# A change to a kernel

A Trainium2 kernel in raw Bass. Each change is traced through the code before it is run; then its result is given, and at the end why.

## The inputs

From the reference program:

~~~python
D_MODEL = 1024
BATCH = 1
SEQ = 256
DEPTH = 2
CHUNK = 64
EPS = 1e-6
ROPE_BASE = 10000.0
RET_HEADS = 4
RET_DIM = 128
RET_VDIM = 128
ATT_HEADS = 8
ATT_DIM = 64
ATT_LEFT_CHUNKS = 8
REL_CLIP = 128
REL_SIZE = CHUNK - 1 + REL_CLIP + 1
SB_HEADS = 16
SB_DIM = 64
SB_BLOCK = 128
N_EXPERTS = 16
N_GROUPS = 4
TOP_K = 2
D_EXPERT = 512
N_EVEN = (DEPTH + 1) // 2
N_ODD = DEPTH // 2
RET_W = RET_HEADS * RET_DIM
RET_VW = RET_HEADS * RET_VDIM
ATT_W = ATT_HEADS * ATT_DIM
EVEN_IN = 2 * RET_W + 2 * RET_VW + 3 * ATT_W
EVEN_MIX = RET_VW + ATT_W
EVEN_SPLITS = (RET_W, 2 * RET_W, 2 * RET_W + RET_VW, 2 * RET_W + 2 * RET_VW,
               2 * RET_W + 2 * RET_VW + ATT_W, 2 * RET_W + 2 * RET_VW + 2 * ATT_W)
SB_W = SB_HEADS * SB_DIM
ODD_IN = 3 * SB_W
HEAD_DIM = 64
ROPE_DIM = HEAD_DIM // 4
ROPE_THETA = 500000.0
Q_BLOCK = 128
FOX_HEADS = D_MODEL // (2 * HEAD_DIM)
NSA_HEADS = D_MODEL // (2 * HEAD_DIM)
NSA_KV_GROUPS = 2
NSA_HPG = NSA_HEADS // NSA_KV_GROUPS
def setup_inputs(seed=0):
    out = dict(first_inputs(seed))
    for name, value in second_inputs(seed + 1).items():
        if name != "x":
            out[name + "_2"] = value
    return out
def setup_inputs(seed=0):
    import zlib
    import numpy as np
    out = dict(_drawn_inputs(seed))
    spreads = {}
    factors = {'att_q_norm_g': 8.0,
     'att_k_norm_g': 3.837,
     'ev_cmp_pos_k_2': 29.431,
     'ev_cmp_pos_v_2': 4.089,
     'od_lambda_2': 8.0,
     'od_subln_g_2': 64.0,
     'att_rel_bias': 3.241}
    for name, (base, spread) in spreads.items():
        noise = np.random.default_rng([zlib.crc32(name.encode()), seed]).standard_normal(out[name].shape)
        drawn = base * np.exp(spread * noise) if base else spread * noise
        out[name] = __import__('jax').numpy.asarray(drawn.astype(out[name].dtype))
    for name, factor in factors.items():
        out[name] = (out[name] * factor).astype(out[name].dtype)
    return out
~~~

## The kernel

This version passes the check below. Parts that the changes do not touch are left out, as marked.

~~~python
import concourse.bass as bass
from concourse import mybir
from contextlib import ExitStack
import numpy as np
F32 = mybir.dt.float32
F32R = mybir.dt.float32r
I32 = mybir.dt.int32
ALU = mybir.AluOpType
ACT = mybir.ActivationFunctionType
AX = mybir.AxisListType
S, D = 256, 1024
TB = S // 128
KD = D // 128
CHUNK = 64
RET_HEADS, RET_DIM = 4, 128
ATT_HEADS = 8
HD = 64
EXPERTS, GROUPS, PER_GROUP, D_EXP = 16, 4, 4, 512
D_FF = 2816
EVEN_IN, ODD_IN, EV_IN, OD_IN = 3584, 3072, 2848, 3072
# ... lines 21 to 23 left out
RING = 3
TILE = 2048
SPLITS = 3
# ... lines 27 to 29 left out
FFN_STEPS = D_FF // FFN_STEP
PASSES = GROUPS
# ... lines 32 to 34 left out
MEM_ORDER = [("k", 0), ("v", 0), ("v", 1), ("k", 1)]
EVEN_ORDER = [0, 1, 4, 5, 2, 6, 3]
PASS_TILES = 6 * PER_GROUP
EV_ORDER = [3, 4, 5, 0, 1, 2]
class Count:
    def __init__(self, sem, at=0):
        self.sem, self.at, self.n = sem, at, 0
    def up(self):
        self.n += 1
        return self.sem, 1
    def now(self):
        return self.sem, self.at + self.n
class Plan:
    def __init__(self):
        self.tiles, self.chunks, self.turns, self.splits = [], [], {}, []
# ... lines 50 to 54 left out
    def tile(self, user="pe", split=True):
# ... lines 56 to 59 left out
            t["order"] = self.pe_tiles
# ... lines 61 to 73 left out
            ready = ("weights_used", self.tiles[tile]["order"] + 1)
# ... lines 75 to 78 left out
        self.chunks.append(dict(q=len(self.chunks), tile=tile, ready=ready, evac=evac, done=self.evac[evac]))
        return len(self.chunks) - 1
    def turn(self, name, items):
        self.turns[name] = (self.n_turns, items)
        self.n_turns += items
def make_plan():
    p = Plan()
    st = {"ada": [], "mem": []}
# ... lines 87 to 97 left out
    def ada(count):
        for _ in range(count):
            j = len(st["ada"])
            st["ada"].append(p.tiles_of(2, user="sum" if j in SUMMED else "ada"))
# ... lines 102 to 104 left out
    def mem():
        st["mem"].append(p.tile(user="mem"))
# ... lines 107 to 117 left out
    for l in range(2):
        p.turn(f"mem{l}", KD)
    p.turn("a0h1", KD)
    for j in range(7):
        group("even_in", "act")
        ada(ADA_EVEN.count(j))
    ada(ADA_A0)
    for j in range(2):
# ... lines 126 to 132 stand in the diff
        group("odd_in", "act", then=mem if j == 1 else lambda: None)
        ada(1 <= j <= ADA_ODD)
# ... lines 135 to 141 stand in the diff
            st["cmp"] = p.tiles_of(2, split=False)
        group("ev_in", "act", min(512, EV_IN - 512 * j))
    p.turn("b0sparse", 8)
    p.turn("b0forget", 8)
    proj("ev_out", D, "dve")
    mem()
# ... lines 148 to 159 left out
def build(nc, a, out):
    plan, st = make_plan()
    tiles, chunks, turns = plan.tiles, plan.chunks, plan.turns
    ctx = ExitStack()
    with ctx:
# ... lines 165 to 176 left out
        X = sb("x_state", [128, TB, D])
        NB = sb("normed", [128, TB, D])
        PR = sb("projected", [128, TB * EVEN_IN])
        QK = sb("qk_features", [128, 16, S])
        AUX = sb("aux", [128, 3072])
# ... lines 182 to 186 left out
        CS = sb("constants", [128, a["consts"].shape[1]])
        GM = sb("feature_gains", [128, 12, KD])
        MOD = sb("modulation", [128, 2, 48])
        SCL = sb("gain_times_scale", [128, 4, KD])
# ... lines 191 to 195 left out
        RW = sb("router_w", [128, KD, EXPERTS])
        RB = sb("router_b", [128, EXPERTS])
        SCR = sb("scratch", [128, 8, 384])
        ST = sb("small", [128, 320])
        VAR = sb("variance", [128, 32])
        ROOT = sb("root", [128, 32])
        RSD = sb("reciprocal_root", [128, 32])
        SS = sb("square_sums", [128, 8])
        PART = sb("partial_variance", [128, 4])
        EPS_ = sb("epsilon", [128, 1])
# ... lines 206 to 219 left out
        ident, ones = CS[:, 0:128], CS[:, 256:384]
        before = CS[:, 128:256]
        strict = CS[:, 128:512]
        upto = CS[:, 512:640]
        after = CS[:, 640:768]
# ... lines 225 to 236 left out
        bias = AUX[:, :].rearrange("p (h n) -> p h n", h=ATT_HEADS)
        HT = QK[:, 0:8, :]
# ... lines 239 to 246 left out
        PS = ctx.enter_context(nc.psum_tensor("banks", [128, 8, 512], F32))
        B = [PS[:, i, :] for i in range(8)]
# ... lines 249 to 254 left out
        high_ready, split_ready = sem("weights_high_ready"), sem("weights_split")
        features_high, features_split = sem("features_high_ready"), sem("features_split")
        feature_turned, ffn_rows = sem("feature_transposed"), sem("ffn_rows_ready")
        weights_used = sem("weights_used")
        chunk_ready = sem("chunk_ready")
        by_name = {"weights_used": weights_used, "chunk_ready": chunk_ready}
        copied = {"act": sem("chunk_taken_by_act"), "dve": sem("chunk_taken_by_dve")}
        ada_used, ada_copied, ada_summed = sem("ada_weights_used"), sem("ada_strips_copied"), sem("ada_summed")
        mem_used, mem_taken = sem("mem_weights_used"), sem("mem_keys_values_taken")
        mod_ready = sem("mod_in_psum")
        mod_taken = sem("mod_taken")
        c_loaded = sem("c_and_a_chunk_loaded")
        turned = sem("transposed")
        turn_taken = [sem("transposed_taken_by_act"), sem("transposed_taken_by_dve")]
# ... lines 269 to 273 left out
        squares = sem("squares_summed")
        var_ready, root_ready, normed = sem("variance_ready"), sem("root_ready"), sem("normed")
        x_ready, consts_made = sem("x_ready"), sem("constants_made")
# ... lines 277 to 296 left out
        scales_ready, gains_loaded, b1_mixed = sem("scales_ready"), sem("gains_loaded"), sem("b1_mixed")
        ask_act, told_act = sem("asked_of_act"), sem("done_by_act")
        plan_ready = sem("routing_ready")
        router_ready = sem("router_products")
# ... lines 301 to 305 left out
        NAMES = ["silu", "hidden", "turned", "turned_high", "turned_split", "y_high", "y_taken", "scattered", "multiplied", "added",
                 "used"]
        moe = {n: sem("moe_" + n) for n in NAMES[:-1]}
# ... lines 309 to 323 left out
        rows_high, rows_by_vector = sem("token_rows_high"), sem("token_rows_by_vector")
        PRR, SCRR, AUXR, NBR = [rounded(name, n) for name, n in (("projected", 5632), ("scratch", 3072), ("aux", 3072),
                                                                 ("normed", TB * D))]
        YH = PRR[:, 0:4096]
        YL = [SCRR[:, 0:2048], AUXR[:, 0:2048]]
        NH = [SCRR[:, 2048:3072], AUXR[:, 2048:3072]]
        NL = [NBR[:, tb * D:(tb + 1) * D] for tb in range(TB)]
        CHOSEN = PRR[:, 4096:4352].rearrange("p (t n) -> p t n", t=TB)
        SEL = CHOSEN.bitcast(F32)
# ... lines 333 to 338 stand in the diff
        FUS = [PR[:, 1536 + 256 * i:1792 + 256 * i] for i in range(2)]
        HHL = PARTS[:, 0:4096].rearrange("p (i k n) -> p k i n", i=2, k=KD)
        FHH, FHL = PARTS[:, 4096:4608], PARTS[:, 4608:5120]
        def slot(n):
            return W[:, n % RING, :]
# ... lines 344 to 352 left out
            s = tiles[n]["split"]
            return [ap.rearrange("p (k n) -> p k n", k=k) for ap in (high(s), low(s))]
        HIGH_AHEAD, LOW_AHEAD = {"a0": (4, 5), "b0": ()}, {"a0": (4, 6), "b0": ()}
        PASS_ORDER = [("g", 0), ("u", 0), ("g", 1), ("u", 1), ("d", 0), ("g", 2), ("u", 2), ("d", 1),
# ... lines 357 to 382 left out
        class Pairs:
# ... lines 384 to 398 left out
            def item(self, i, P):
                name = self.name
                kind, p, b = name[:2], i, 0
# ... lines 402 to 476 left out
        def _(eng):
# ... lines 478 to 490 left out
            def load(n, src):
                for i in range(2):
                    free(n, i)
                    load_half(n, i, src)
# ... lines 495 to 498 left out
            def ada(count=1):
# ... lines 500 to 509 left out
                eng.wait_ge(weights_used, tiles[plan.splits[s]]["order"] + 1)
# ... lines 511 to 513 left out
            def mem():
                kind, l = MEM_ORDER[loaded_mems[0]]
                load(st["mem"][loaded_mems[0]], a[{"k": "ca_wk_2", "v": "ca_wv_2"}[kind]][l])
                loaded_mems[0] += 1
            def stream(name, w):
                for j, (ts, _) in enumerate(st[name]):
                    group(ts, w[j])
            mats = {"g": "exp_w_gate", "u": "exp_w_up", "d": "exp_w_down"}
            def expert_source(l, kind, group, e, half):
                w = a[mats[kind]][l].rearrange("(g e) i x p n -> g e i x p n", e=PER_GROUP)
                return w[group, e, half]
# ... lines 525 to 542 stand in the diff
                eng.wait_ge(plan_ready, 2 * l + 1)
                over = eng.value_load(FLAG[0:1, 0:1], min_val=0, max_val=1)
                group = eng.value_load(FLAG[0:1, 1:2], min_val=0, max_val=GROUPS - 1)
                with eng.If(over == 1):
                    eng.wait_ge(split_ready, 2 * (tiles[base + PASSES * PASS_TILES + SPLITS - 1]["split"] + 1))
                    for i, (kind, e) in enumerate(PASS_ORDER):
                        for half in range(2):
                            n = 2 * i + half
                            if n >= RING:
                                eng.wait_ge(ovf[l]["used"], n - RING + 1)
# ... lines 553 to 556 left out
            def feed_forward(l):
                base = st[f"ffn{l}"]
# ... lines 559 to 563 left out
                first_split = tiles[base]["split"]
                if tiles[base - 1]["user"] == "mem":
                    eng.wait_ge(mem_used, tiles[base - 1]["order"] + 1)
                with eng.Fori(0, (FFN_STEPS - 1) // 2) as it:
                    for j in range(6):
                        n = base + 2 + j
                        src = source(j % 3, it * 2 + 1 + j // 3)
# ... lines 571 to 627 left out
        def _(eng):
# ... lines 629 to 636 left out
                eng.wait_ge(split_ready, 2 * (tiles[n]["split"] + 1))
# ... lines 638 to 652 left out
            def stay_busy(bank, count):
                for _ in range(count):
                    eng.matmul(B[bank][:, :], FILL[:, :], FILL[:, :].unsqueeze(1).to_broadcast([128, 4, 128]),
                               start=True, stop=True, skip_group_check=True)
            def turn(name, source, busy=()):
                first, items = turns[name]
                for i in range(items):
                    x = first + i
                    if i >= 4 and busy:
                        stay_busy(4, busy[i - 4])
                    if x >= 4:
                        eng.wait_ge(turn_taken[x % 2], (x - 4) // 2 + 1)
                    for tb in range(TB):
                        mm = eng.transpose(B[x % 4][:, tb * 128:(tb + 1) * 128], source(i, tb), ident)
                    mm.then_inc(*trn.up())
            def turns_taken(name):
                first, items = turns[name]
                for e in range(2):
                    eng.wait_ge(turn_taken[e], (first + items) // 2)
# ... lines 672 to 719 left out
                              (high(tiles[t]["split"])[:, 0:4 * n], low(tiles[t]["split"])[:, 0:4 * n])]
# ... lines 721 to 730 left out
            def project(name, width=lambda j: 512, between=lambda j: None, fresh=None, halfway=lambda j: None):
                for j, (ts, qs) in enumerate(st[name]):
                    group(ts, qs, width(j), None if j else fresh, lambda: halfway(j))
                    between(j)
            def ada_part(j, i, bank):
                if j in IN_SPLITS:
                    n = IN_SPLITS.index(j)
                    if i == 0:
                        eng.wait_ge(chunk_loaded[n], 16 + 32)
                    w = (IN_HIGH, IN_LOW)[i][:, (len(st["even_in"]) * 2 - 3 + n) % SPLITS, :]
                else:
                    t = st["ada"][j][i]
                    loaded(t)
                    w = slot(t)
                w = w.rearrange("p (k n) -> p k n", k=4)
                for k in range(4):
                    mm = eng.matmul(B[bank][32 * k:32 * (k + 1), :], CF[:, 4 * i + k:4 * i + k + 1].to_broadcast([128, 32]),
                                    w[:, k, :], start=i == 0, stop=i == 1, skip_group_check=True)
                mm.then_inc(ada_used, 1)
            def ada_parts(j, bank):
                for i in range(2):
                    ada_part(j, i, bank)
            def modulate(j, bank, after=0, at=0):
                acc, bank = ACC[j % 2], B[bank]
                if j in SUMMED:
                    column = ones[:, 0:1]
                    eng.wait_ge(ada_summed, 2 * (tiles[st["ada"][j][1]]["order"] + 1))
                else:
                    column = one_in_32
                    eng.wait_ge(ada_copied, STRIPS.index(j) + 1)
                if after:
                    eng.wait_ge(mod_taken, after)
                if (j % 12) // 2 in (2, 5):
                    mm = eng.matmul(bank[:, :], column.to_broadcast([128, 128]), acc, start=True, stop=True)
                else:
                    for i in range(4):
                        mm = eng.matmul(bank[:, at + i:at + i + 1], acc[:, i * 128:(i + 1) * 128], column,
                                        start=True, stop=True)
                mm.then_inc(mod_ready, 1)
# ... lines 770 to 785 left out
            def turn_normed(name, busy=()):
                normed_n[0] += 1
                eng.wait_ge(normed, normed_n[0])
                turn(name, lambda i, tb: NB[:, tb, i * 128:(i + 1) * 128], busy)
# ... lines 790 to 978 left out
            def scatter(m, taken, sources):
                for c in range(4):
                    h, tb = c // 2, c % 2
                    backs = [BACK[:, back * S + tb * 128:back * S + (tb + 1) * 128] for back, _ in sources]
                    for i, (_, y) in enumerate(sources):
                        eng.matmul(B[4 + c][:, :], backs[i], YH[:, y * D + h * 512:y * D + (h + 1) * 512],
                                   start=i == 0, stop=False)
                    if c == 0:
                        eng.wait_ge(m["y_taken"], taken)
                    for i, (_, y) in enumerate(sources):
# ... lines 989 to 1001 stand in the diff
                eng.matmul(B[7][:, 4:8], ones, hot[:, 0, :], start=True, stop=False)
                eng.matmul(B[7][:, 4:8], before, hot[:, 1, :], start=False, stop=True)
                eng.matmul(B[7][:, 8:12], ones, hot[:, 0, :], start=True, stop=False)
                eng.matmul(B[7][:, 8:12], ones, hot[:, 1, :], start=False, stop=True).then_inc(router_ready, 1)
# ... lines 1006 to 1013 stand in the diff
                combine_weights()
                stay_busy(0, 6)
                eng.wait_ge(mod_taken, 16 + 8 * l)
                first_split = tiles[base]["split"]
                with eng.Fori(0, PASSES) as p:
                    def wait_tile(i):
                        eng.wait_ge(split_ready, p * 2 * PASS_TILES + 2 * (first_split + i + 1))
                        return high(first_split + i), low(first_split + i)
                    experts_pass(moe, p + PASSES * l, p + 5 * l, wait_tile, False)
# ... lines 1023 to 1118 left out
                            mm.then_inc(feature_turned, 2)
                    features_wait(RET_HEADS)
# ... lines 1121 to 1134 stand in the diff
            turn_normed("a1h1", (2, 2, 2, 2))
            def in_odd(j):
                if 2 <= j:
                    modulate(14 + j, 2 + j % 2, 13 + j)
# ... lines 1139 to 1142 left out
            eng.wait_ge(mod_taken, 20)
            P1 = pview(ODD_IN)
            eng.wait_ge(copied["act"], chunks[st["odd_in"][-1][1][-1]]["done"])
# ... lines 1146 to 1148 left out
            def stick_scores(t):
# ... lines 1150 to 1152 left out
                for to, keys, asks in ((slice(0, 256), slice(0, 128), slice(0, 256)),
                                       (slice(256, 384), slice(128, 256), slice(128, 256))):
                    for e in range(2):
                        rows = slice(HD * e, HD * (e + 1))
# ... lines 1157 to 1160 left out
            for t in range(STICKS + 2):
# ... lines 1162 to 1173 left out
                if t >= 2:
# ... lines 1175 to 1180 left out
                    for e in range(2):
                        h, rows = 2 * (t - 2) + e, slice(HD * e, HD * (e + 1))
                        v = [P1[:, jb, 2048 + HD * h:2048 + HD * (h + 1)] for jb in range(TB)]
                        eng.matmul(B[6][rows, 0:256], v[0], A[:, e, 0:256], start=True, stop=False)
                        mm = eng.matmul(B[6][rows, 128:256], v[1], A[:, e, 256:384], start=False, stop=True)
                    mm.then_inc(stick_valued, 1)
                if t in (2, 4, 6, 8):
                    modulate(19 + t // 2, 7, 19 + t // 2)
# ... lines 1189 to 1198 stand in the diff
            HC = ST[:, 0:60]
            def sparse_source(i, tb):
# ... lines 1201 to 1297 left out
                s0, f0 = tiles[base]["split"], FFN_STEPS * l
# ... lines 1299 to 1364 left out
        def _(eng):
# ... lines 1366 to 1375 left out
            def splits(end):
                while at_split[0] < end:
                    s = at_split[0]
                    at_split[0] += 1
                    t = tiles[plan.splits[s]]
                    for i in range(2):
                        eng.wait_ge(w_loaded[t["slot"]][i], t["loaded"])
                        if s >= SPLITS and i == 0:
                            eng.wait_ge(weights_used, tiles[plan.splits[s - SPLITS]]["order"] + 1)
                        eng.activation(half_of(high(s), i, t["size"]), half_of(slot(t["n"]), i, t["size"]), ACT.Copy)\
                           .then_inc(high_ready, 1)
# ... lines 1387 to 1391 left out
            def take_turned(name, dst, affine=None, split=False):
                first, items = turns[name]
                for i in range(items):
                    x = first + i
                    if x % 2 == 0:
                        eng.wait_ge(turned, x + 1)
                        if affine is None or affine(i) is None:
                            ins = eng.activation(dst(i), B[x % 4][:, 0:S], ACT.Copy)
                        else:
                            g, s = affine(i)
                            if s is None:
                                ins = eng.activation(dst(i), B[x % 4][:, 0:S], ACT.Copy, scale=g)
                            else:
                                ins = eng.activation(dst(i), B[x % 4][:, 0:S], ACT.Identity, scale=g, bias=s)
                        ins.then_inc(turn_taken[0], 1)
                    if split and i % 2 == 1:
                        high_features(i - 1, 2, (x + 1) // 2)
# ... lines 1409 to 1423 left out
                    last = min(end, tiles[ts[1]]["split"] + 3)
# ... lines 1425 to 1428 left out
            sq, warmed = [0], [0]
            def warm(function):
                warmed[0] += 1
                eng.activation(WARM[:, warmed[0] - 1:warmed[0]], EPS_[:, :], function)
            def square(dst, src, at):
                sq[0] += 1
                eng.activation(dst, src, ACT.Square, accum_out=SS[:, at:at + 1]).then_inc(squares, 1)
# ... lines 1436 to 1442 left out
            def norm_x(n):
                warm(ACT.Sqrt)
                for tb in range(TB):
                    if n:
                        eng.wait_ge(x_ready, 2 * n - 1 + tb)
                    elif tb == 0:
                        eng.wait_ge(x_loaded, 16)
                    square(NB[:, tb, :], X[:, tb, :], tb)
                    if n:
                        eng.wait_ge(squares, sq[0])
                        eng.activation(ROOT[:, tb:tb + 1], SS[:, tb:tb + 1], ACT.Sqrt, scale=1.0 / D, bias=EPS_[:, :])\
                           .then_inc(root_ready, 1)
# ... lines 1455 to 1460 stand in the diff
                eng.wait_ge(squares, sq[0])
                eng.activation(ROOT[:, to:to + 1], SS[:, sums:sums + 1], ACT.Sqrt, scale=1.0 / D,
                               bias=PART[:, part:part + 1]).then_inc(root_ready, 1)
            def norm_rows(places):
                seen = set()
                for i, (bank, h, tb, ready) in enumerate(places):
# ... lines 1467 to 1487 left out
            def norm_project(name, done):
                qs = [(q, j, tb) for j, (_, pair_) in enumerate(st[name]) for tb, q in enumerate(pair_)]
                warm(ACT.Sqrt)
                for j, (ts, _) in enumerate(st[name]):
                    splits(tiles[ts[1]]["split"] + 3)
                norm_rows(chunk_places(qs))
                norm_new_x(done)
            def await_ask():
                asked[0] += 1
                eng.wait_ge(ask_act, asked[0])
# ... lines 1498 to 1568 left out
            def experts_pass(m, P, G, l, y, used_at, high_at, exact):
# ... lines 1570 to 1615 left out
                eng.wait_ge(m["used"], used_at(2 * PLACE["d", 3] + 1))
                for h in range(2):
# ... lines 1618 to 1636 stand in the diff
                        for x in range(2):
                            eng.wait_ge(w_loaded[t["slot"]][x], t["loaded"] + p * (16 * PASS_TILES // RING))
                            if x == 0:
                                eng.wait_ge(weights_used, p * PASS_TILES + (t["order"] - SPLITS + 1))
                            eng.activation(half_of(high(t["split"]), x), half_of(slot(t["n"]), x), ACT.Copy)\
# ... lines 1642 to 1648 left out
            def feature(i):
                return HT[:, i, :]
            def copy_ada(j, bank):
                eng.wait_ge(ada_used, 2 * (STRIPS.index(j) + 1))
                eng.activation(ACC[j % 2], B[bank][:, :], ACT.Copy).then_inc(ada_copied, 1)
            def take_mem(m, halves):
                kind, l = MEM_ORDER[m]
# ... lines 1656 to 1679 left out
            end = tiles[st["even_in"][-1][0][1]]["split"] + 1
# ... lines 1681 to 1686 left out
                last = min(end, tiles[ts[1]]["split"] + 3)
# ... lines 1688 to 1711 left out
            def in_a0(t):
# ... lines 1713 to 1718 left out
                if t <= 3:
                    copy_ada(10 + t, 6)
                if t == 3:
                    eng.wait_ge(ada_used, 2 * (STRIPS.index(IN_SPLITS[-1]) + 1))
            copy_ada(9, 6)
            attention(Pairs("a0", P0), HIGH_AHEAD["a0"], in_a0)
# ... lines 1725 to 1737 stand in the diff
            take_project("odd_in", lambda j, tb: P1[:, tb, j * 512:(j + 1) * 512],
                         tiles[st["odd_in"][-1][0][1]]["split"] + 1)
            take_turned("a1qk", lambda i: QK[:, i, :], lambda i: (HD ** -0.5, None) if i < 8 else None)
            eng.preload_act_table_set("natural_log_exp_and_others")
            for t in range(STICKS + 3):
                if t < STICKS:
                    eng.wait_ge(stick_scored, t + 1)
                    g = stick_logs_at(t)
                    eng.activation(g, stick_banks(t), ACT.Abs).then_inc(*done.up())
                    eng.wait_ge(*done.now())
                    eng.activation(g, g, ACT.Exp, scale=-1.0).then_inc(*done.up())
                    eng.wait_ge(*done.now())
                    eng.activation(g, g, ACT.Ln, bias=1.0).then_inc(stick_log, 1)
# ... lines 1751 to 1755 left out
                if 2 <= t < STICKS + 2:
                    eng.wait_ge(stick_valued, t - 1)
                    eng.activation(HH[:, t - 2, :], B[6][:, 0:S], ACT.Copy).then_inc(stick_high, 1)
# ... lines 1759 to 1767 stand in the diff
            P2 = pview(EV_IN)
            first_split = tiles[st["ev_in"][0][0][0]]["split"]
            for j, (ts, qs) in enumerate(st["ev_in"]):
                lo = 512 * EV_ORDER[j]
                splits(first_split + (4, 6, 8, 10, 11, 12)[j])
                if j == 4:
                    eng.wait_ge(gates_summed, 1)
                    eng.activation(CT, B[2][:, 0:S], ACT.Copy).then_inc(gates_copied, 1)
                if j == 5:
                    eng.wait_ge(cmp_dve, 4)
                    eng.activation(ST[:, 60:120], ST[:, 60:120], ACT.Tanh, scale=0.7978845608028654).then_inc(cmp_act, 1)
# ... lines 1779 to 1797 left out
            for e in range(2):
                rows = slice(HD * e, HD * (e + 1))
# ... lines 1800 to 1810 left out
                s = tiles[st[f"caq{l}"][0]]["split"]
# ... lines 1812 to 1820 left out
            def feed_forward(l):
# ... lines 1822 to 1824 left out
                splits(tiles[st[f"caq{l}"][0]]["split"] + 5)
                base, f0 = tiles[st[f"ffn{l}"]], FFN_STEPS * l
# ... lines 1827 to 1859 left out
                end = tiles[st[f"ffn{l}"] + 3 * FFN_STEPS - 1]["order"] + 1
# ... lines 1861 to 1885 left out
        def _(eng):
            vec = Count(vec_done)
            V = eng.tensor_tensor
            told, roots, sqn = [0], [0], [0]
            def settle():
                eng.wait_ge(*vec.now())
# ... lines 1892 to 1894 left out
            def wide(ap, *shape):
                return ap.to_broadcast(list(shape))
# ... lines 1897 to 1900 left out
            def splits(end):
                while at_split[0] < end:
                    s = at_split[0]
                    at_split[0] += 1
                    n = plan.splits[s]
                    for i in range(2):
                        eng.wait_ge(high_ready, 2 * s + i + 1)
                        low_half(s, n, i, tiles[n]["size"])
# ... lines 1909 to 1912 left out
            def take_turned(name, dst, affine=None, split=False):
# ... lines 1914 to 1937 left out
            def normalise(src):
# ... lines 1939 to 1942 left out
                ins.then_inc(normed, 1)
            def norm_x():
                sqn[0] += TB
                for tb in range(TB):
                    roots[0] += 1
                    eng.wait_ge(root_ready, roots[0])
                    eng.reciprocal(RSD[:, tb:tb + 1], ROOT[:, tb:tb + 1]).then_inc(*vec.up())
# ... lines 1950 to 1963 stand in the diff
                        tmp = PR[:, (q % 4) * 512:(q % 4 + 1) * 512]
                        V(tmp, B[4 + q % 4][:, :], GB[:, gate, j * 512:(j + 1) * 512], ALU.mult).then_inc(copied["dve"], 1)
# ... lines 1966 to 1971 stand in the diff
            taken = copied["dve"]
            def low_parts(count, gain=None, first=0):
# ... lines 1974 to 1990 left out
            def add_normed(gain, places, done, new=True):
                seen = set()
                for i, (bank, h, tb) in enumerate(places):
# ... lines 1994 to 1997 left out
                    to = slice(h * 512, (h + 1) * 512)
                    V(NB[:, tb, to], B[bank][:, :], GB[:, gain, to], ALU.mult).then_inc(taken, 1)
                    if tb in seen:
# ... lines 2001 to 2005 left out
                        for x in range(2):
                            to = slice(x * 512, (x + 1) * 512)
# ... lines 2008 to 2026 left out
                splits(tiles[st[name][1][0][1]]["split"] + 3)
# ... lines 2028 to 2119 left out
            def copy_ada(j, bank):
                eng.wait_ge(ada_used, 2 * (STRIPS.index(j) + 1))
                eng.tensor_copy(ACC[j % 2], B[bank][:, :]).then_inc(ada_copied, 1)
# ... lines 2123 to 2128 left out
                    acc, t = ACC[j % 2], tiles[st["ada"][j][k // 4]]
# ... lines 2130 to 2144 left out
            def ada_take(j, bank, at=0):
                l, i = j // 12, j % 12
                if i == 4:
                    eng.wait_ge(gates_loaded, 16 * (l + 1))
                eng.wait_ge(mod_ready, j + 1)
                bank, to = B[bank], MOD[:, l, 4 * i:4 * i + 4]
                ada_taken[0] += 1
                if i // 2 in (2, 5):
                    g = GB[:, int(i // 2 == 5), (i % 2) * 512:(i % 2 + 1) * 512]
                    V(g, bank[:, :], g, ALU.add).then_inc(mod_taken, 1)
                else:
                    V(to, bank[:, at:at + 4], ABF[:, l, 4 * i:4 * i + 4], ALU.add).then_inc(mod_taken, 1)
                if i in (3, 9):
                    n = 2 * l + i // 6
                    eng.wait_ge(mod_taken, ada_taken[0])
                    at = 8 + 24 * (i // 6)
                    eng.scalar_tensor_tensor(out=SCL[:, n, :], in0=MOD[:, l, at:at + 8], scalar=1.0, in1=GM[:, n, :],
                                             op0=ALU.add, op1=ALU.mult).then_inc(scales_ready, 1)
            def route(l):
# ... lines 2164 to 2193 left out
                V(hot, mark, wide(gid.unsqueeze(2), 128, TB, GROUPS), ALU.is_equal).then_inc(groups_chosen, 1)
                base, rest = ST[:, 232:234], ST[:, 234:236]
                eng.tensor_scalar(base, gid, 8.0, float(SLOTS), ALU.add, ALU.mult).then_inc(*vec.up())
                settle()
                eng.tensor_scalar(rest, base, -1.0, float(SLOTS * (GROUPS - 1)), ALU.mult, ALU.add).then_inc(*vec.up())
                G = [SCR[:, tb, 0:64].rearrange("p (g j i) -> p g j i", g=4, j=4) for tb in range(TB)]
                E = [SCR[:, 2 + tb, 0:64].rearrange("p (g j i) -> p g j i", g=4, j=4) for tb in range(TB)]
                other = [wide(v4(sel)[:, tb].unsqueeze(2), 128, 4, 4, 4) for tb in range(TB)]
# ... lines 2202 to 2209 stand in the diff
                eng.tensor_reduce(pos, rk, AX.X, ALU.add).then_inc(*vec.up())
                settle()
                late, slot_in = ST[:, 230:232], ST[:, 236:238]
                eng.scalar_tensor_tensor(out=late, in0=pos, scalar=float(SLOTS), in1=rest, op0=ALU.is_ge, op1=ALU.mult)\
                   .then_inc(*vec.up())
                V(slot_in, pos, base, ALU.add).then_inc(*vec.up())
# ... lines 2216 to 2325 left out
            def add_scattered(m, l, n0):
                for c in range(4):
# ... lines 2328 to 2332 left out
                    eng.wait_ge(m["multiplied"], n)
                    xs = X[:, tb, h * 512:(h + 1) * 512]
# ... lines 2335 to 2352 stand in the diff
                        t = tiles[first["n"] + i]
                        for x in range(2):
                            eng.wait_ge(high_ready, p * 2 * PASS_TILES + (2 * t["split"] + x + 1))
                            low_half(t["split"], t["n"], x)
                    experts_pass(moe, p + PASSES * l, p + 5 * l, p,
                                 lambda i: p * PASS_TILES + (first["order"] + i + 1), low_at, False)
# ... lines 2359 to 2365 left out
            def feature(i):
# ... lines 2367 to 2389 left out
            def in_even(j):
# ... lines 2391 to 2404 left out
                if j == 3:
                    eng.wait_ge(a0_squared, 4)
                    for x in range(2):
                        for tb in range(TB):
                            to = 16 * tb + 8 * x
# ... lines 2410 to 2428 left out
            def in_a0(t):
# ... lines 2430 to 2439 left out
                if t == 1:
                    for i in range(2):
                        parts[0] += 2
                        eng.wait_ge(features_high, parts[0])
                        hl, hh = [ap[:, 2 * i:2 * i + 2, :].rearrange("p k n -> p (k n)") for ap in (HL, HH)]
                        V(hl, B[2 + i][:, :], hh.bitcast(F32), ALU.subtract).then_inc(features_split, 2)
# ... lines 2446 to 2455 stand in the diff
            def in_odd(j):
                if j >= 2:
                    ada_take(14 + j, 2 + j % 2)
            eng.tensor_scalar(minus_upto, before, 1.0, None, ALU.subtract).then_inc(*vec.up())
            eng.tensor_scalar(minus_ones, ones, -1.0, None, ALU.mult).then_inc(*vec.up())
            eng.tensor_copy(stick_ident, ident).then_inc(*vec.up())
            eng.tensor_scalar(stick_mask, strict, 1.0, 2.0 ** 100, ALU.subtract, ALU.mult).then_inc(*vec.up())
# ... lines 2463 to 2467 left out
            for t in range(STICKS + 3):
# ... lines 2469 to 2474 left out
                if 2 <= t < STICKS + 2:
                    eng.wait_ge(stick_high, t - 1)
                    V(HL[:, t - 2, :], B[6][:, 0:S], HH[:, t - 2, :].bitcast(F32), ALU.subtract).then_inc(stick_split, 1)
                if t < STICKS:
                    ada_steps(2)
                if t in (2, 4, 6, 8):
# ... lines 2481 to 2489 stand in the diff
            P2 = pview(EV_IN)
            ANG, N_, CSB = SCR[:, 0, 0:32], SCR[:, 0, 32:64], SCR[:, 4, 0:32]
# ... lines 2492 to 2646 left out
                s = tiles[st[f"caq{l}"][0]]["split"]
# ... lines 2648 to 2654 left out
                splits(tiles[st[f"caq{l}"][0]]["split"] + 5)
# ... lines 2656 to 2823 left out
    lead, (rows, columns) = w.shape[:-2], w.shape[-2:]
    blocks, steps = columns // width, rows // (256 * tiles)
    w = w.reshape(lead + (tiles, 2, steps, 128, blocks, width))
    at = len(lead)
    order = tuple(range(at)) + tuple(at + i for i in (4, 0, 1, 3, 2, 5))
# ... lines 2829 to 2851 left out
    rows = [g("norm1_g")[0], g("norm2_g")[0], g("norm1_g")[1], g("norm2_g")[1]]
# ... lines 2853 to 2863 left out
    at = np.clip(np.arange(S)[:, None] - np.arange(S)[None, :], -(CHUNK - 1), 128) + CHUNK - 1
# ... lines 2865 to 2881 left out
~~~

## The check

Each version is built for the chip and then run in the instruction-level simulator with its race detector on. The run must end, and the outputs must be finite and agree with the reference within bounds. A version can fail by a data race, a semaphore race, a deadlock, NaN or inf, wrong values, a read of memory that it has not written, or a refusal by the build. The simulator fills memory that was never written with NaN and refuses most reads of bytes that still belong to an earlier tile.

## Change 1, to the kernel above

~~~diff
--- before.py
+++ after.py
@@ -126,7 +126,7 @@
         ada(j)
         group("even_out", "dve")
     ada(ADA_OUT - 1)
-    p.turn("a0h2", KD)
+    p.turn("a0raw", 4)
     experts(0)
     p.turn("a1h1", KD)
     for j in range(6):
@@ -135,7 +135,7 @@
     p.turn("a1qk", 16)
     ada(ADA_A1)
     proj("odd_out", D, "dve")
-    p.turn("a1h2", KD)
+    p.turn("a1raw", 4)
     experts(1)
     for j in EV_ORDER:
         if j == EV_ORDER[-1]:
@@ -333,6 +333,8 @@
         SLOT_ROWS = PR[:, 5640:6664]
         BACK = PRR[:, 4352:5632]
         WSL = PR[:, 5632:5636]
+        RWG = PR[:, 6664:6792].rearrange("p (k n) -> p k n", k=KD)
+        ROUTER_SHIFT = PR[:, 6792:6808]
         FSG = [PR[:, 256 * i:256 * (i + 1)] for i in range(2)]
         FHE = PR[:, 512:1024]
         FGS = [PR[:, 1024 + 256 * i:1280 + 256 * i] for i in range(2)]
@@ -525,18 +527,17 @@
             def experts(l):
                 base = st[f"moe{l}"]
                 first_split = tiles[base]["split"]
-                for n in range(base - RING, base):
-                    if "split" in tiles[n]:
-                        eng.wait_ge(split_ready, 2 * tiles[n]["split"] + 2)
-                    else:
-                        eng.wait_ge({"ada": ada_used, "mem": mem_used}[tiles[n]["user"]], tiles[n]["order"] + 1)
-                with eng.Fori(0, PASSES) as g:
+                for i, (kind, e) in enumerate(PASS_ORDER):
+                    for half in range(2):
+                        load(base + 2 * i + half, expert_source(l, kind, 0, e, half))
+                with eng.Fori(0, PASSES - 1) as g:
                     for i, (kind, e) in enumerate(PASS_ORDER):
                         for half in range(2):
                             n = base + 2 * i + half
-                            src = expert_source(l, kind, g, e, half)
+                            src = expert_source(l, kind, g + 1, e, half)
+                            done = 2 * (first_split + 2 * i + half - RING + PASS_TILES)
                             for x in range(2):
-                                eng.wait_ge(split_ready, 2 * (first_split + 2 * i + half - RING) + x + 1 + g * 2 * PASS_TILES)
+                                eng.wait_ge(split_ready, done + x + 1 + g * 2 * PASS_TILES)
                                 load_half(n, x, src)
             def overflow(l):
                 base = st[f"moe{l}"]
@@ -989,13 +990,36 @@
                         mm = eng.matmul(B[4 + c][:, :], backs[i], YL[h][:, y * 512:(y + 1) * 512],
                                         start=False, stop=i == len(sources) - 1)
                     mm.then_inc(m["scattered"], 1)
+            def shift_products(l):
+                for k in range(KD):
+                    mm = eng.matmul(B[2][:, 0:EXPERTS], MOD[:, l, 24 + k:25 + k].to_broadcast([128, 128]), RW[:, k, :],
+                                    start=k == 0, stop=k == KD - 1)
+            def turn_raw(tb, first, rows):
+                eng.wait_ge(x_ready, rows)
+                for h in range(2):
+                    for k in range(4):
+                        at = (4 * h + k) * 128
+                        mm = eng.transpose(B[first + h][:, k * 128:(k + 1) * 128], X[:, tb, at:at + 128], ident)
+                    mm.then_inc(*trn.up())
             def route(l):
-                for tb in range(TB):
+                eng.wait_ge(scales_ready, 3 * l + 3)
+                normed_n[0] += TB
+                turn_raw(0, 2, 4 * l + 1)
+                if l == 0:
+                    ada_part(15, 0, 6)
+                    eng.wait_ge(mod_taken, 15)
+                turn_raw(1, 0, 4 * l + 2)
+                seen = turns[f"a{l}raw"][0] // 2
+                for tb, taken in enumerate(turn_taken):
                     for k in range(KD):
-                        mm = eng.matmul(B[6][:, tb * 16:(tb + 1) * 16], HT[:, k, tb * 128:(tb + 1) * 128], RW[:, k, :],
+                        if k % 4 == 0:
+                            eng.wait_ge(taken, seen + k // 4 + 1)
+                        mm = eng.matmul(B[4 + tb][:, tb * 16:(tb + 1) * 16], HT[:, k, tb * 128:(tb + 1) * 128], RWG[:, k, :],
                                         start=(k == 0), stop=(k == KD - 1))
-                mm.then_inc(router_ready, 1)
-                stay_busy(0, 5)
+                    mm.then_inc(router_ready, 1)
+                if l == 0:
+                    ada_part(15, 1, 6)
+                stay_busy(0, 0 if l == 0 else 5)
                 hot = ST[:, 256:264].rearrange("p (t g) -> p t g", t=TB)
                 eng.wait_ge(groups_chosen, l + 1)
                 eng.matmul(B[7][:, 0:4], before, hot[:, 0, :], start=True, stop=True)
@@ -1006,8 +1030,10 @@
             def experts(l):
                 route(l)
                 base = st[f"moe{l}"]
-                stay_busy(0, 8)
-                eng.wait_ge(rows_by_vector, 5 * l + 1)
+                if l == 0:
+                    modulate(15, 6, at=260)
+                stay_busy(0, 2 if l == 0 else 4)
+                eng.wait_ge(rows_by_vector, 6 * l + 2)
                 gather(5 * l)
                 turn_rows(5 * l)
                 eng.wait_ge(plan_ready, 2 * l + 2)
@@ -1121,14 +1147,13 @@
             attention(Pairs("a0", P0), in_a0)
             eng.wait_ge(mod_taken, 13)
             eng.wait_ge(out_split, PAIR_OUTS["a0"])
-            eo = [q for _, qs in st["even_out"] for q in qs]
-            project("even_out", halfway=lambda j: modulate(14, 1, at=4) if j else ada_parts(14, 0))
-            eng.wait_ge(copied["dve"], chunks[eo[1]]["done"])
-            ada_parts(15, 6)
-            eng.wait_ge(mod_taken, 15)
-            turn_normed("a0h2")
-            turns_taken("a0h2")
-            modulate(15, 7, at=260)
+            def within_out(j):
+                if j == 0:
+                    ada_parts(14, 0)
+                    shift_products(0)
+                else:
+                    modulate(14, 1, at=4)
+            project("even_out", halfway=within_out)
             experts(0)
             eng.wait_ge(moe["multiplied"], 2)
             mem_steps(16, [half_of(B[5], i, 512) for i in range(2)])
@@ -1189,10 +1214,7 @@
             stay_busy(0, 11)
             eng.wait_ge(mod_taken, 24)
             eng.wait_ge(stick_split, STICKS)
-            project("odd_out")
-            stay_busy(0, 13)
-            turn_normed("a1h2")
-            turns_taken("a1h2")
+            project("odd_out", halfway=lambda j: None if j else shift_products(1))
             experts(1)
             P2 = pview(EV_IN)
             LF = ST[:, 0:256].rearrange("p (t n) -> p t n", t=TB)
@@ -1455,6 +1477,19 @@
                 if not n:
                     eng.wait_ge(squares, sq[0])
                     take_root(SS, TB, D)
+            def norm_and_take_raw(l):
+                warm(ACT.Sqrt)
+                for tb in range(TB):
+                    eng.wait_ge(x_ready, 4 * l + 1 + tb)
+                    square(NB[:, tb, :], X[:, tb, :], tb)
+                    eng.wait_ge(squares, sq[0])
+                    eng.activation(ROOT[:, tb:tb + 1], SS[:, tb:tb + 1], ACT.Sqrt, scale=1.0 / D, bias=EPS_[:, :])\
+                       .then_inc(root_ready, 1)
+                    if tb == 0:
+                        for h in range(2):
+                            eng.wait_ge(turned, turns[f"a{l}raw"][0] + h + 1)
+                            eng.activation(HT[:, 4 * h:4 * h + 4, 0:128], B[2 + h].rearrange("p (k n) -> p k n", k=4), ACT.Copy)\
+                               .then_inc(turn_taken[0], 1)
             def root_of(sums, part, to):
                 roots[0] += 1
                 eng.wait_ge(var_ready, roots[0])
@@ -1618,19 +1653,24 @@
                     ins = eng.activation(YH[:, bass.ds(y * D + h * 512, 512)], B[h][:, :], ACT.Copy)
                 ins.then_inc(m["y_high"], 1)
             def experts(l):
+                first = tiles[st[f"moe{l}"]]
                 for tb in range(TB):
-                    ins = eng.activation(NH[tb], NB[:, tb, :], ACT.Copy)
-                ins.then_inc(rows_high, 1)
-                first = tiles[st[f"moe{l}"]]
-                splits(first["split"] + SPLITS)
-                eng.wait_ge(router_ready, 2 * l + 1)
-                eng.activation(ST[:, 0:32], B[6][:, 0:32], ACT.Sigmoid).then_inc(*told.up())
+                    eng.wait_ge(normed, 3 * l + tb + 3)
+                    eng.activation(NH[tb], NB[:, tb, :], ACT.Copy).then_inc(rows_high, 1)
+                    if tb == 0:
+                        warm(ACT.Sigmoid)
+                await_ask()
+                eng.activation(ST[:, 0:32], ST[:, 0:32], ACT.Sigmoid).then_inc(*told.up())
+                if l == 0:
+                    copy_ada(15, 6)
+                splits(first["split"] + 2)
                 take_rows(5 * l)
                 take_gathered(5 * l, l, 0)
                 eng.wait_ge(xg_taken, 36 * l + 4)
                 high_gathered(0)
-                eng.wait_ge(rows_by_vector, 5 * l + 5)
+                eng.wait_ge(rows_by_vector, 6 * l + 6)
                 high_gathered(1)
+                splits(first["split"] + SPLITS)
                 with eng.Fori(0, PASSES) as p:
                     def high_at(i):
                         t = tiles[first["n"] + i]
@@ -1725,13 +1765,11 @@
             splits(tiles[st["even_out"][-1][0][1]]["split"])
             copy_ada(14, 0)
             take_project("even_out", None, tiles[st["even_out"][-1][0][1]]["split"] + 1)
-            norm_x(1)
-            copy_ada(15, 6)
-            eng.wait_ge(scales_ready, 2)
-            take_turned("a0h2", feature, lambda i: (SCL[:, 1, i:i + 1], MOD[:, 0, 24 + i:25 + i]))
+            splits(tiles[st["moe0"]]["split"] + 1)
+            norm_and_take_raw(0)
             experts(0)
             norm_x(2)
-            eng.wait_ge(scales_ready, 3)
+            eng.wait_ge(scales_ready, 4)
             take_turned("a1h1", feature, lambda i: (SCL[:, 2, i:i + 1], MOD[:, 1, i:i + 1]), True)
             take_mem(0, B[5].rearrange("p (a n) -> p a n", a=2))
             P1 = pview(ODD_IN)
@@ -1759,9 +1797,7 @@
                 if t >= STICKS:
                     splits(at_split[0] + 1)
             take_project("odd_out", None)
-            norm_x(3)
-            eng.wait_ge(scales_ready, 4)
-            take_turned("a1h2", feature, lambda i: (SCL[:, 3, i:i + 1], MOD[:, 1, 24 + i:25 + i]))
+            norm_and_take_raw(1)
             experts(1)
             norm_whole_x(8)
             take_features(KD, lambda k: GM[:, 4, k:k + 1])
@@ -1950,14 +1986,42 @@
                     settle()
                     ins = eng.tensor_scalar(NB[:, tb, :], X[:, tb, :], RSD[:, tb:tb + 1], None, ALU.mult)
                 ins.then_inc(normed, 1)
+            def norm_and_take_raw(l):
+                sqn[0] += TB
+                for tb in range(TB):
+                    roots[0] += 1
+                    eng.wait_ge(root_ready, roots[0])
+                    eng.reciprocal(RSD[:, tb:tb + 1], ROOT[:, tb:tb + 1]).then_inc(*vec.up())
+                    settle()
+                    eng.tensor_scalar(NB[:, tb, :], X[:, tb, :], RSD[:, tb:tb + 1], None, ALU.mult).then_inc(normed, 1)
+                    if tb == 0:
+                        for h in range(2):
+                            eng.wait_ge(turned, turns[f"a{l}raw"][0] + h + 3)
+                            eng.tensor_copy(HT[:, 4 * h:4 * h + 4, 128:256], B[h].rearrange("p (k n) -> p k n", k=4))\
+                               .then_inc(turn_taken[1], 1)
+            def fold_gains(l):
+                eng.wait_ge(scales_ready, 3 * l + 2)
+                V(RWG, RW[:, :, :], wide(SCL[:, 2 * l + 1, :].unsqueeze(2), 128, KD, EXPERTS), ALU.mult).then_inc(*vec.up())
+                eng.tensor_copy(ROUTER_SHIFT, B[2][:, 0:EXPERTS]).then_inc(scales_ready, 1)
+            def take_logits(l):
+                for tb in range(TB):
+                    eng.wait_ge(router_ready, 3 * l + tb + 1)
+                    to = slice(tb * EXPERTS, (tb + 1) * EXPERTS)
+                    ins = eng.scalar_tensor_tensor(out=ST[:, to], in0=B[4 + tb][:, to], scalar=RSD[:, tb:tb + 1],
+                                                   in1=ROUTER_SHIFT, op0=ALU.mult, op1=ALU.add)
+                ins.then_inc(ask_act, 1)
+            def low_rows(l, tb):
+                eng.wait_ge(rows_high, 2 * l + tb + 1)
+                V(NL[tb], NB[:, tb, :], NH[tb].bitcast(F32), ALU.subtract).then_inc(rows_by_vector, 1)
             def project(name, end=len(plan.splits), between=lambda j: None, before=lambda j: None):
                 for j, (ts, _) in enumerate(st[name]):
                     before(j)
                     splits(min(end, tiles[ts[1]]["split"] + 3))
                     between(j)
-            def add_projected(name, gate, end=len(plan.splits)):
+            def add_projected(name, gate, end=len(plan.splits), ahead=lambda j: None, behind=lambda j: None):
                 for j, (ts, qs) in enumerate(st[name]):
                     splits(min(end, tiles[ts[1]]["split"] + 3))
+                    ahead(j)
                     for tb, q in enumerate(qs):
                         c = chunks[q]
                         eng.wait_ge(by_name[c["ready"][0]], c["ready"][1])
@@ -1966,6 +2030,7 @@
                         eng.wait_ge(copied["dve"], c["done"])
                         xs = X[:, tb, j * 512:(j + 1) * 512]
                         V(xs, xs, tmp, ALU.add).then_inc(*((x_ready, 1) if j == 1 else vec.up()))
+                    behind(j)
             def finish_x():
                 for tb in range(TB):
                     eng.memset(FINI[:, tb:tb + 1], 0.0).then_inc(x_ready, 1)
@@ -2202,8 +2267,9 @@
                 own = [wide(v4(sel)[:, tb].unsqueeze(3), 128, 4, 4, 4) for tb in range(TB)]
                 for tb in range(TB):
                     V(E[tb], other[tb], own[tb], ALU.is_equal).then_inc(*vec.up())
+                low_rows(l, 1)
                 eng.wait_ge(groups_chosen, l + 1)
-                eng.wait_ge(router_ready, 2 * l + 2)
+                eng.wait_ge(router_ready, 3 * l + 3)
                 rk, pos = ST[:, 204:212].rearrange("p (t g) -> p t g", t=TB), ST[:, 212:214]
                 V(rk, B[7][:, 0:8].rearrange("p (t g) -> p t g", t=TB), hot, ALU.mult).then_inc(*vec.up())
                 settle()
@@ -2335,18 +2401,16 @@
                     V(xs, xs, TMP[c % 2], ALU.add).then_inc(m["added"], 1)
                 eng.wait_ge(m["added"], n0 + 4)
             def experts(l):
-                eng.wait_ge(rows_high, l + 1)
-                for tb in range(TB):
-                    ins = V(NL[tb], NB[:, tb, :], NH[tb].bitcast(F32), ALU.subtract)
-                ins.then_inc(rows_by_vector, 1)
                 first = tiles[st[f"moe{l}"]]
-                splits(first["split"] + SPLITS)
+                low_rows(l, 0)
+                take_logits(l)
+                route(l)
                 if l == 0:
-                    ada_take(15, 7, 260)
-                route(l)
+                    ada_take(15, 6, 260)
                 take_gathered(5 * l, l, 1)
                 low_gathered(5 * l)
                 copy_back(5 * l, 0)
+                splits(first["split"] + SPLITS)
                 eng.wait_ge(backs_copied, 5 * l + 1)
                 with eng.Fori(0, PASSES) as p:
                     def low_at(i):
@@ -2446,10 +2510,13 @@
                 if t <= 5:
                     ada_take(8 + t, 7 if t <= 4 else 1)
             attention(Pairs("a0", P0), LOW_AHEAD["a0"], in_a0)
-            add_projected("even_out", 0, tiles[st["even_out"][-1][0][1]]["split"] + 1)
-            ada_take(14, 1, 4)
-            norm_x()
-            take_turned("a0h2", feature, lambda i: (SCL[:, 1, i:i + 1], MOD[:, 0, 24 + i:25 + i]))
+            def in_even_out(j):
+                if j:
+                    ada_take(14, 1, 4)
+                    splits(tiles[st["moe0"]]["split"] + 1)
+            add_projected("even_out", 0, tiles[st["even_out"][-1][0][1]]["split"] + 1, in_even_out,
+                          lambda j: None if j else fold_gains(0))
+            norm_and_take_raw(0)
             experts(0)
             norm_x()
             take_turned("a1h1", feature, lambda i: (SCL[:, 2, i:i + 1], MOD[:, 1, i:i + 1]), True)
@@ -2481,9 +2548,8 @@
                     ada_take(19 + t // 2, 7)
                 if t >= STICKS:
                     splits(at_split[0] + 1)
-            add_projected("odd_out", 0)
-            norm_x()
-            take_turned("a1h2", feature, lambda i: (SCL[:, 3, i:i + 1], MOD[:, 1, 24 + i:25 + i]))
+            add_projected("odd_out", 0, behind=lambda j: None if j else fold_gains(1))
+            norm_and_take_raw(1)
             experts(1)
             norm_whole_x()
             low_parts(KD, lambda k: GM[:, 4, k:k + 1])
~~~

### Trace

1. Hunks in order.
 - Plan: turns `a0h2`/`a1h2` (8 items each) become `a0raw`/`a1raw` (4 each).
 - New views: `RWG` = PR[6664:6792], `ROUTER_SHIFT` = PR[6792:6808].
 - Loader `experts`: first pass unrolled with `load`, then `Fori(0, PASSES - 1)`.
 - PE: `shift_products` (B[2]), `turn_raw` (B[2],B[3] then B[0],B[1]), router sums in B[4],B[5], ada 15 and its modulation in B[6], new `rows_by_vector`, `scales_ready`, `router_ready` numbers.
 - ACT: `norm_and_take_raw`, per-block `NH`, sigmoid in place in ST[0:32], two more `warm` calls, splits moved.
 - DVE: `norm_and_take_raw`, `fold_gains`, `take_logits`, `low_rows`, `ahead`/`behind` hooks.

2. Space of the views. PR has TB * EVEN_IN = 7168 columns. `SLOT_ROWS` ends at 6664, RWG at 6792, the shift at 6808, so all fit. P1 spans 6144 columns and P2 5696, both below 6664. P0 spans all 7168, so `fold_gains(0)` overwrites part of it. It runs after DVE has met the ready counts of both j=0 chunks of `even_out`, and PE issued those matmuls after attention and after `out_split`. The P0 readers are finished.

3. Algebra. The old logits were (x·r·SCL + MOD)·RW. The new ones are RSD * (x·(SCL·RW)) + MOD·RW. Token is the output partition, so RSD[:, tb:tb+1] is the correct per-partition scalar. MOD columns 24..31 are i=6,7, the shift matching scale columns 32..39 (`at = 8 + 24`). They are ready: layer 0 waits `mod_taken` 13, layer 1 waits 24.

4. `scales_ready`. j=3 gives 1, j=9 gives 2, fold 0 waits 2 and gives 3. j=15 gives 4 and ACT now waits 4 before `a1h1`. j=21 gives 5, fold 1 waits 3+2=5 and gives 6. PE waits 3 and 6. The RWG write carries only a `vec` increment, but it precedes the copy that raises `scales_ready` on the same queue, and the Trainium skill states VectorE's queue is strict FIFO. Every number agrees.

5. Is B[2] complete when `fold_gains` copies it? `shift_products` is issued halfway through group j=0, so it precedes the last j=0 chunk. `behind(0)` runs after DVE waited for both chunks. The skill's tensor-engine page says matmuls complete in program order, so the wait covers it. `turn_raw(0)` overwrites B[2] only after `scales_ready` 3 or 6, meaning after that copy.

6. B[0], B[1]. ada 14 fills B[0]; ACT copies it and `modulate(14, 1)` waits for `ada_copied`. DVE takes B[1] and raises `mod_taken` to 15, for which PE waits before `turn_raw(1)`. Transposed data: 4 transposes per bank × 128 columns = 512 columns, one bank. The copies put k 4h..4h+3 in HT[:, :, 0:128] for block 0 and 128:256 for block 1, as the router reads them.

7. Turn counts with first item F (even): `trn` rises four times. ACT waits F+1, F+2; DVE waits F+3, F+4. Each taker increments its semaphore twice. PE waits F//2+1 at k=0 and F//2+2 at k=4 for block 0 on ACT, the same for block 1 on DVE. Four items leave the later counts aligned.

8. Banks of chunks. Four `even_out` chunks occupy B[4..7]. `turn_raw(0)` waits `x_ready` 4l+1, which follows DVE's reads of three chunks; `turn_raw(1)` waits 4l+2, which follows the fourth. B[6] is touched after the first of these. If even_in's 14 chunks are all that precede, `even_out` starts at q=14, so B[6] is its first chunk and is free. B[4] and B[5] are written after the second wait. The removed wait on `eo[1]` is therefore implied.

9. `router_ready`: block 0, block 1, group counts, i.e. 3 per layer. DVE waits 3l+1, 3l+2, 3l+3. While DVE reads B[4], PE works on B[5], then B[6] and B[0], all other banks. DVE's later reading of ROUTER_SHIFT is ordered through PE, which had waited on its increment. `ask_act` is raised once and `await_ask` counts once.

10. `normed`: DVE now raises it by 2 per expert layer. ACT waits 3,4 and 6,7, which needs two earlier increments: `a0h1` and, it appears, one memory normalisation; that line is left out. The stride (2 for experts, 1 for `a1h1`) is 3, and PE adds TB.

11. `NH[0]` overlays scratch and `NL` overlays normed. Could ACT write NH[0] while PE still projects? ACT has first waited `turned` F+2, and PE issues those transposes after the projection. NH is written after `normed`, and `low_rows` waits 2l+tb+1 before replacing NB in place. `rows_by_vector` goes from 1+4 to 2+4 per layer: gather waits 6l+2, ACT 6l+6.

12. Loader: 24 tiles per pass. At g=0, tile 0, half 0, the wait is 2(first+21)+1, the half of pass 0 that last held the slot. At g=2 it adds 96. Tile 23 waits for tile 20 of its own pass. `load` uses `free` for pass 0; tiles base-2, base-1 are ada 15, base-3 the last `even_out` tile.

13. Deadlock? DVE's `ahead(1)` needs the first expert tile's high half. ACT needs tile base loaded, which needs the last `even_out` tile split; DVE already split it at j=0 because `split+3` reaches `end`. ACT's second expert split follows sigmoid; it needs `ada_part(15, 0, 6)`, issued earlier by PE. The third comes after gathering and needs `ada_part(15, 1, 6)`, also earlier. No cycle forms.

14. PE `modulate(15, 6, at=260)` waits `ada_copied`; ACT copies B[6] after both parts. DVE takes it after `route`. Does `gather` or `turn_rows` use B[6] before that read? Their bodies are left out; the `mod_taken` 16 wait stands after them. WARM's width is also left out, with two added columns in use.

15. Forecast: it passes. The riskiest new access is DVE's copy of B[2] beside PE's reuse of it, closed by `eng.wait_ge(scales_ready, 3 * l + 3)`. What remains is the hidden bank choice of `gather` and the width of WARM.

Verdict before the run: it passes the check (chance of passing: 77 in 100).

### Result

The version passed the check. It also gave the right result on a Trainium2 chip.

## Why change 1 passed

A near version failed with a data race:

~~~text
PsumBankConflict: PSUM bank conflict (core 0): DVE READ(banks) and the earlier PE WRITE(banks) both use PSUM bank 5, partitions 0-31, and nothing orders them: the earlier instruction is PE instruction #749 and engine DVE is only synchronized with PE instructions through #740.
Prior Instruction I-2607 :  PE Matmult wait:S[weights_loaded0b]>=240 out=[dt.float32@banks_set+2560:[[4096, 32], [1, 512]]] in=[dt.float32@weight_ring_set:[[6144, 128], [1, 512]], dt.float32@c_features_set:[[8, 128], [0, 32]]] start_tensor_calc=True stop_tensor_calc=False tile_size=(128, 32) tile_position=(0, 0) 
[cut]
~~~

From that version to this one (the hunks that bear on the fault; 2 others are left out):

~~~diff
--- before.py
+++ after.py
@@ -1007,5 +1007,5 @@
                 turn_raw(0, 2, 4 * l + 1)
                 if l == 0:
-                    ada_part(15, 0, 5)
+                    ada_part(15, 0, 6)
                     eng.wait_ge(mod_taken, 15)
                 turn_raw(1, 0, 4 * l + 2)
@@ -1015,9 +1015,9 @@
                         if k % 4 == 0:
                             eng.wait_ge(taken, seen + k // 4 + 1)
-                        mm = eng.matmul(B[6][:, tb * 16:(tb + 1) * 16], HT[:, k, tb * 128:(tb + 1) * 128], RWG[:, k, :],
+                        mm = eng.matmul(B[4 + tb][:, tb * 16:(tb + 1) * 16], HT[:, k, tb * 128:(tb + 1) * 128], RWG[:, k, :],
                                         start=(k == 0), stop=(k == KD - 1))
                     mm.then_inc(router_ready, 1)
                 if l == 0:
-                    ada_part(15, 1, 5)
+                    ada_part(15, 1, 6)
                 stay_busy(0, 0 if l == 0 else 5)
                 hot = ST[:, 256:264].rearrange("p (t g) -> p t g", t=TB)
@@ -1663,5 +1663,5 @@
                 eng.activation(ST[:, 0:32], ST[:, 0:32], ACT.Sigmoid).then_inc(*told.up())
                 if l == 0:
-                    copy_ada(15, 5)
+                    copy_ada(15, 6)
                 splits(first["split"] + 2)
                 take_rows(5 * l)
@@ -2008,5 +2008,5 @@
                     eng.wait_ge(router_ready, 3 * l + tb + 1)
                     to = slice(tb * EXPERTS, (tb + 1) * EXPERTS)
-                    ins = eng.scalar_tensor_tensor(out=ST[:, to], in0=B[6][:, to], scalar=RSD[:, tb:tb + 1],
+                    ins = eng.scalar_tensor_tensor(out=ST[:, to], in0=B[4 + tb][:, to], scalar=RSD[:, tb:tb + 1],
                                                    in1=ROUTER_SHIFT, op0=ALU.mult, op1=ALU.add)
                 ins.then_inc(ask_act, 1)
~~~

The tightest place is PE's early start on ada 15. `turn_raw(0, 2, 4 * l + 1)` waits only for `x_ready` 1, which DVE raises after adding chunk (j=1, tb=0). Chunk (j=1, tb=1) may still be unread.

With 14 `even_in` chunks first, `B[4 + q % 4]` puts the `even_out` chunks in banks 6, 7, 4 and 5, so the unread one is in bank 5. The near version issued `ada_part(15, 0, 5)` there. The message shows that write: offset 2560 = 5 × 512, `start_tensor_calc=True`, partitions 0-31, PE #749, with DVE synchronized only through #740. The DVE read is not named; it is likely the multiply of that last chunk.

The passing line `ada_part(15, 0, 6)` takes the bank of chunk 14, which DVE read before `x_ready` 1. Bank 5 is first written by the router sums, after `turn_raw(1, 0, 4 * l + 2)`.

The near version also put both router sums in `B[6]`, so DVE could read block 0 while PE wrote block 1. `B[4 + tb]` separates them; no run shows that conflict.

The PSUM page of the Trainium skill decides it: two engines must be kept apart by bank × quadrant, and a collision is an error. The version also gave the right result on the chip.

The trace in hindsight. The forecast was right. Step 8 decided it: it placed `B[6]` as the first `even_out` chunk and kept `B[4]` and `B[5]` behind the second `x_ready` wait. Step 9 covered the separate router banks. Step 8 rested on 14 earlier chunks; the near message, naming bank 5, fits that count. Left-out lines carried the second earlier `normed` increment in step 10, ada 15 as the last two tiles before the experts in step 12, and the banks of `gather` in step 14. The pass settles the doubts about `gather`'s banks and the width of `WARM` for this version.

To carry over. When PE work is moved ahead of a consumer's last read, compute which rotating PSUM bank that read uses and check that the new write goes to another bank or that a wait before the new write covers the read. When a result is consumed in parts while PE writes the next part, check that the parts lie in different banks.
